# A change to a kernel

A Trainium2 kernel in raw Bass. Each change is traced through the code before it is run; then its result is given, and at the end why.

## The inputs

From the reference program:

~~~python
D_MODEL = 1024
BATCH = 1
SEQ = 1024
DEPTH = 2
GRID_W = 64
CTX_LEN = 256
CONV_WIDTH = 3
D_CONV = 512
N_DIFF_HEADS = 4
DIFF_QK_DIM = 64
DIFF_V_DIM = 128
D_ATTN = N_DIFF_HEADS * DIFF_V_DIM
N_FOURIER_GROUPS = 8
FOURIER_GROUP = D_MODEL // N_FOURIER_GROUPS
D_FF = 4 * D_MODEL
Q_BLOCK = 128
ROPE_BASE = 10000.0
LN_EPS = 1e-6
SUBLN_EPS = 1e-5
DEEPNORM_ALPHA = (2.0 * DEPTH) ** 0.25
DEEPNORM_BETA = (8.0 * DEPTH) ** -0.25
N_EVEN = (DEPTH + 1) // 2
N_ODD = DEPTH // 2
COL_CONV = 3 * D_CONV
COL_Q = N_DIFF_HEADS * 2 * DIFF_QK_DIM
COL_K = N_DIFF_HEADS * 2 * DIFF_QK_DIM
COL_V = D_ATTN
Q0 = COL_CONV
K0 = Q0 + COL_Q
V0 = K0 + COL_K
D_IN = V0 + COL_V
DEPTH_2 = 1
N_META = 16
D_MIX = D_MODEL
D_POOL = D_MIX // 4
POOL_WINDOWS = (2, 4, 8, 16)
POOL_GROUPS = len(POOL_WINDOWS)
POOL_GW = D_POOL // POOL_GROUPS
D_CONV_2 = D_MIX // 4
CONV_K = 31
D_RNN = D_MIX - D_POOL - D_CONV_2
RG_HEADS = 8
RG_HD = D_RNN // RG_HEADS
RG_CONV_K = 4
RG_C = 8.0
D_FF_2 = 4 * D_MODEL
def setup_inputs(seed=0):
    out = dict(first_inputs(seed))
    for name, value in second_inputs(seed + 1).items():
        if name != "x":
            out[name + "_2"] = value
    return out
def setup_inputs(seed=0):
    import zlib
    import numpy as np
    out = dict(_drawn_inputs(seed))
    spreads = {}
    factors = {'ctx': 4.651,
     'ada_b': 4.2,
     'lambda_qk': 8.0,
     'subln_g': 8.0,
     'convb_dw_b_2': 6.079,
     'convb_ln_g_2': 3.813,
     'convb_ln_b_2': 8.0,
     'rg_b_a_2': 31.682,
     'rg_b_x_2': 8.0,
     'pool_scale_2': 3.05}
    for name, (base, spread) in spreads.items():
        noise = np.random.default_rng([zlib.crc32(name.encode()), seed]).standard_normal(out[name].shape)
        drawn = base * np.exp(spread * noise) if base else spread * noise
        out[name] = __import__('jax').numpy.asarray(drawn.astype(out[name].dtype))
    for name, factor in factors.items():
        out[name] = (out[name] * factor).astype(out[name].dtype)
    return out
~~~

## The kernel

This version passes the check below. Parts that the changes do not touch are left out, as marked.

~~~python
import math
from contextlib import ExitStack
import numpy as np
import concourse.bass as bass
from concourse import mybir
P = 128
F32 = mybir.dt.float32
F32R = mybir.dt.float32r
ALU = mybir.AluOpType
ACT = mybir.ActivationFunctionType
AX_X = mybir.AxisListType.X
T = 1024
# ... lines 13 to 25 left out
HEADS = 4
# ... lines 27 to 47 left out
    start, at, groups = {}, 0, []
# ... lines 49 to 58 left out
class Signal:
    def __init__(self, sem, step, of):
        self.sem, self.step, self.of = sem, step, of
        self.count, self.value = 0, {}
    def inc(self, *key):
        self.count += self.step
        if key and key in self.value and self.value[key] != self.count:
            raise ValueError(f"{self.sem} {key} is signalled twice or in another order")
        self.value[key] = self.count
        return self.sem, self.step
    def also(self, *key):
        self.value[key] = self.count
    def at(self, *key):
        if key not in self.value and not self.of.counting:
            raise KeyError(f"{self.sem} {key}")
        return self.sem, self.value.get(key, 0)
    def now(self):
        return self.sem, self.count
class Waits:
    def __init__(self, engine):
        self.engine, self.seen = engine, {}
    def wait_ge(self, sem, value):
        if value > self.seen.get(id(sem), 0):
            self.seen[id(sem)] = value
            self.engine.wait_ge(sem, value)
# ... lines 84 to 93 left out
        for signal, of in self.free[slot]:
# ... lines 95 to 98 left out
    def of(self, *key):
        return self.where.get(key, 0)
# ... lines 101 to 106 left out
    def __init__(self, pieces, after=None, gate=None, zero=False, size=UNIT, ada=None, att=None):
        self.pieces, self.after, self.gate, self.zero = pieces, after, gate, zero
        self.size, self.ada, self.att = size, ada, att
        self.spot, self.before, self.left_by = None, [], ()
class Kernel:
# ... lines 112 to 129 left out
    def place(self, name, at, shape, dtype=F32):
        return self.nc.alloc_sbuf_tensor_at(name, shape, dtype, offset=self.base + at)
    def allocate(self):
        self.base = (self.nc.sbuf_base + 31) // 32 * 32
        self.col_at, self.col_groups, n_cols = vector_columns()
        at = 0
# ... lines 136 to 148 left out
        self.small = sb("small", [P, N_SMALL, 16])
# ... lines 150 to 185 left out
        self.prob0 = [place(f"prob0{i}", h_at + i * row, [P, KEYS]) for i in range(2)]
        self.prob1 = [place(f"prob1{i}", h_at + (2 + i) * row, [P, KEYS]) for i in range(2)]
        self.PT = [place(f"PT{i}", h_at + (4 + i) * row, [P, KEYS // P, P]) for i in range(2)]
        self.prob0.append(place("prob02", u_at + 40 * KB, [P, KEYS]))
# ... lines 190 to 236 left out
        self.banks, self.act_temp, self.stages, self.smalls = Ring(8), Ring(3), Ring(4), Ring(N_SMALL)
        self.rings = [self.banks, self.act_temp, self.stages, self.smalls]
# ... lines 239 to 246 left out
        self.act_done, self.normed = s("act_done"), s("normed")
        self.ada_row_ok = s("ada_row_ok")
        self.consts_ok, self.cols_ok, self.lam_ok = s("consts_ok"), s("cols_ok"), s("lam_ok")
        self.step, self.measured, self.scaled = s("dve_step"), s("measured"), s("scaled")
        self.ada_x_ok, self.mod_ok, self.lo, self.gated_ok = s("ada_x_ok"), s("mod_ok"), s("lo"), s("gated_ok")
        self.h_added, self.gate_spread = s("h_added"), s("gate_spread")
        self.dve_done, self.zeroed, self.dve_hat = s("dve_done"), s("zeroed"), s("dve_hat")
        self.dve_gained, self.folded = s("dve_gained"), s("folded")
        self.ident_ok, self.pool_gained = s("ident_ok"), s("pool_gained")
        self.pool_step, self.pool_done, self.att_lo = s("pool_step"), s("pool_done"), s("att_lo")
        self.pool_gated, self.pool_folded, self.pool_lo = s("pool_gated"), s("pool_folded"), s("pool_lo")
# ... lines 258 to 270 left out
        at = self.col_at[name] + i
# ... lines 272 to 276 left out
    def plan_units(self):
# ... lines 278 to 314 left out
        both = lambda what, h: [(what, h, c) for c in range(NCH)]
# ... lines 316 to 384 left out
        counts = (("q", 4), ("k", 4), ("v", 4), ("conv", 12), ("att", 24), ("mix", 8), ("mlp0", 64), ("table", 4),
                  ("fout", 8), ("mlp1", 64), ("in2", 14), ("small", 1), ("rg", 1), ("out2", 8), ("mlp2", 64))
        self.first, at = {}, 0
# ... lines 388 to 396 left out
    def place_units(self):
        conv, mix, fout, in2 = (self.first[name] for name in ("conv", "mix", "fout", "in2"))
        slots = dict(zip(range(mix, mix + 8), (0, 1, 2, 3, 4, 0, 1, 2)))
# ... lines 400 to 404 left out
        for u in self.units:
# ... lines 406 to 412 left out
            if u.att or u.ada or u.s < mix:
                u.page = ring % N_RAW
            else:
                if u.s == mix:
# ... lines 417 to 431 left out
            if not u.ada and not u.att and u.s >= mix:
                left[hi] = left[lo] = [("done", u.s)]
        for u in self.split[:mix]:
# ... lines 435 to 473 left out
        u.before = [("product", (name, blk - 1), "6")] if blk and (what, j) == ("u", 1) else left[hi] + (left[lo] if early else [])
# ... lines 475 to 490 left out
    def low_done(self, s):
        return (self.pool_lo if self.first["mix"] <= s < self.first["mix"] + GATED else self.lo).at("w", s)
    def wait_left(self, on, ends):
        for kind, *of in ends:
# ... lines 495 to 500 left out
            else:
                on.wait_ge(*(self.att_lo.at("w", of[0].s) if of[0].att else self.low_done(of[0].s)))
# ... lines 503 to 505 left out
    on = Waits(sp)
    a, at = k.a, 0
# ... lines 508 to 552 left out
    before = {4: 0, 5: 1, 6: 4, 7: 6}
# ... lines 554 to 560 left out
def dve_ada(k, dve, on, u, acc):
# ... lines 562 to 575 left out
    else:
        on.wait_ge(*k.ada_x_ok.at(layer, part, i - 1))
        dve.scalar_tensor_tensor(acc, u.raw, c, acc, ALU.mult, ALU.add).then_inc(*k.ada_x_ok.inc(layer, part, i))
# ... lines 579 to 585 left out
def dve_mod(k, dve, on, layer, part, conds=1):
# ... lines 587 to 590 left out
    one = 1.0 if part in (1, 4) else 0.0
    for cond, mod in enumerate((k.mod[:, layer], k.mod_ctx)[:conds]):
        m = dve.scalar_tensor_tensor(mod[:, KT * part:KT * part + KT], ps[:, cond], one, bias,
                                     ALU.add, ALU.add)
# ... lines 595 to 602 left out
def dve_gate_row(k, dve, on, layer, which):
    col = 24 * which + 16
    on.wait_ge(*k.mod_ok.at(layer, col // 8))
    on.wait_ge(*k.lo.now())
# ... lines 607 to 621 left out
def dve_measure(k, dve, on, src, rows, width, rms, *key):
    n = k.smalls.take(on, key)
    s = k.small[:, n, :]
# ... lines 625 to 628 left out
    on.wait_ge(*k.step.now())
    m = dve.bn_aggr(s[0:rows, 12:14], s[0:rows, 0:6 * parts])
    if rms:
        m.then_inc(*k.step.inc())
        on.wait_ge(*k.step.now())
        m = dve.tensor_scalar(s[0:rows, 13:14], s[0:rows, 12:13], s[0:rows, 12:13], s[0:rows, 13:14], ALU.mult, ALU.add)
    m.then_inc(*k.measured.inc(*key))
def act_root(k, act, on, rows, *key):
    s = k.small[0:rows, k.smalls.of(*key), :]
    on.wait_ge(*k.measured.at(*key))
    act.activation(s[:, 14:15], s[:, 13:14], ACT.Sqrt, bias=k.eps[0:rows, 0:1]).then_inc(*k.rooted.inc(*key))
def dve_scale(k, dve, on, rows, rms, *key):
    s = k.small[0:rows, k.smalls.of(*key), :]
    on.wait_ge(*k.rooted.at(*key))
    m = dve.reciprocal(s[:, 15:16], s[:, 14:15])
    if not rms:
        m.then_inc(*k.step.inc())
        on.wait_ge(*k.step.now())
        m = dve.tensor_scalar(s[:, 14:15], s[:, 12:13], s[:, 15:16], -1.0, ALU.mult, ALU.mult)
    m.then_inc(*k.scaled.inc(*key))
def scale_bias(k, rows, rms, *key):
    s = k.small[0:rows, k.smalls.of(*key), :]
# ... lines 651 to 682 left out
def pool_start(k, pool, on):
    pool.memset(k.ident[:], 0.0).then_inc(*k.pool_step.inc())
    on.wait_ge(*k.pool_step.now())
# ... lines 686 to 693 left out
def act_start(k, act, on):
# ... lines 695 to 700 left out
    def hat(t):
        src, dst, _ = token_tile(k, t)
        act_root(k, act, on, P, "x", t)
        scale, bias = scale_bias(k, P, False, "x", t)
        on.wait_ge(*k.scaled.at("x", t))
# ... lines 706 to 714 left out
    act.activation(k.lam[:, 2:4], k.lam[:, 0:2], ACT.Exp).then_inc(*k.act_done.inc("lam"))
# ... lines 716 to 719 left out
def dve_start(k, dve, on):
# ... lines 721 to 724 left out
    at = 0
# ... lines 726 to 734 left out
    on.wait_ge(*k.step.now())
    dve.tensor_reduce(k.lam[:, 0:2], pairs, AX_X, ALU.add).then_inc(*k.lam_ok.inc("sums"))
    on.wait_ge(*k.act_done.at("lam"))
    dve.tensor_tensor(k.lam[:, 4:5], k.lam[:, 3:4], k.lam[:, 2:3], ALU.subtract).then_inc(*k.step.inc())
    on.wait_ge(*k.step.now())
    dve.tensor_scalar(k.lam[:, 4:5], k.lam[:, 4:5], -LAM_INIT, None, ALU.add).then_inc(*k.lam_ok.inc())
# ... lines 741 to 759 left out
def pe_turn_chunk(k, pe, on, stage, c, src, ready, groups=range(KT)):
# ... lines 761 to 776 left out
def dve_turn_chunk(k, dve, on, stage, c, between=None):
# ... lines 778 to 864 left out
def act_project(k, act, on):
    on.wait_ge(*k.mod_ok.at(0, 0))
    scale, shift = (lambda i: k.mod[:, 0, 8 + i:9 + i]), (lambda i: k.mod[:, 0, i:i + 1])
# ... lines 868 to 877 left out
    def rope(what, h, c):
        on.wait_ge(*k.up_done.at("project", (what, h), c))
        n = take_stage(k, on, what, h, c)
        act.activation(k.stage[n][:], k.bank("up", "project", (what, h), c), ACT.Copy,
# ... lines 882 to 923 left out
def dve_project(k, dve, on):
    swap = [(i + 16) % 32 for i in range(32)]
    sw, xcos = k.temp[3], k.temp[4]
    def rope(what, h, c):
# ... lines 928 to 932 left out
        on.wait_ge(*k.dve_done.now())
        dve.stream_shuffle(sw[:], st[:], swap).then_inc(*k.step.inc())
        dve.tensor_tensor(xcos[:], st[:], k.rope_cos[:, s], ALU.mult)
        on.wait_ge(*k.step.now())
        dve.tensor_tensor(sw[:], sw[:], k.rope_sin[:, s], ALU.mult).then_inc(*k.step.inc())
        on.wait_ge(*k.step.now())
        dve.tensor_tensor(st[:], sw[:], xcos[:], ALU.add).then_inc(*k.dve_done.inc(what, h, c))
# ... lines 940 to 963 left out
    for i in range(4):
        cv = k.cv[i % 2]
        for part in range(3):
            m = 3 * i + part
            for c in range(NCH):
                s = slice(c * CH, (c + 1) * CH)
                x = k.bank("up", "project", ("conv", m), c)
                on.wait_ge(*k.up_done.at("project", ("conv", m), c))
                if part == 1:
                    on.wait_ge(*k.taken.at("conv", m - 1, c))
                    dve.tensor_tensor(k.gv[:, 1 + c * CH:1 + (c + 1) * CH], x, k.conv_gc[:, s], ALU.mult).then_inc(
                        *k.dve_done.inc("conv", m, c))
                elif part == 2:
                    n = take_stage(k, on, "conv", i, c)
                    on.wait_ge(*k.step.now())
                    dve.tensor_tensor(k.stage[n][:], x, cv[:, s], ALU.mult).then_inc(*k.dve_done.inc("conv", m, c))
            if part == 1:
                w = [k.columns("conv_w", 4 * tap + i) for tap in range(3)]
                on.wait_ge(*k.dve_done.at("conv", m, 1))
                on.wait_ge(*k.step.now())
                dve.tensor_scalar(cv[:], k.gv[:, 0:T], w[0], None, ALU.mult).then_inc(*k.step.inc())
                for tap in (1, 2):
                    on.wait_ge(*k.step.now())
                    dve.scalar_tensor_tensor(cv[:], k.gv[:, tap:tap + T], w[tap], cv[:], ALU.mult, ALU.add).then_inc(
                        *k.step.inc())
            if m < 7:
                dve_weights(k, dve, on, k.first["conv"] + 5 + m)
            if m in (2, 6):
                dve_mod(k, dve, on, 0, 3 + m // 6)
    dve_mod(k, dve, on, 0, 5)
    dve_gate_row(k, dve, on, 0, 0)
def pool_project(k, pool, on):
    on.wait_ge(*k.ada_summed.at(0, 0))
    pool.dma_start(k.rope_cos[:], k.a["rope_cos"]).then_inc(*k.cos_in.inc())
    pool.dma_start(k.rope_sin[:], k.a["rope_sin"]).then_inc(*k.sin_in.inc())
    def store(dst, src, ready, *key):
        on.wait_ge(*ready.at(*key))
        pool.dma_start(dst, src).then_inc(*k.store[k.stages.of(*key)].inc(*key))
    for c in range(NCH):
        s = slice(c * CH, (c + 1) * CH)
        for i in range(HEADS):
            store(k.d_q[i, :, s], k.stage[k.stages.of("q", i, c)][:], k.dve_done, "q", i, c)
    for h in range(HEADS):
        for c in range(NCH):
            store(k.d_k[h, :, c * CH:(c + 1) * CH], k.stage[k.stages.of("k", h, c)][:], k.dve_done, "k", h, c)
        store(k.d_kc[h], k.stage[k.stages.of("kc", h)][:, 0:CTX], k.taken, "kc", h)
    for t in range(TT + CTT):
        store(k.d_v[t * P:(t + 1) * P, :], k.stage[k.stages.of("v", t)][:], k.taken, "v", t)
    for m in range(12):
        for key in ATT_IN_PROJECT.get(m, ()):
            low_att_unit(k, pool, on, k.att[key])
        if m % 3 == 2:
            for c in range(NCH):
                key = ("conv", m // 3, c)
                on.wait_ge(*k.dve_done.at("conv", m, c))
                pool.dma_start(k.d_conv[m // 3, :, c * CH:(c + 1) * CH], k.stage[k.stages.of(*key)][:]).then_inc(
                    *k.store[k.stages.of(*key)].inc(*key))
T_PARTS = ((0, 4), (4, 4), (8, 2))
T_BANKS = (6, 7, 6)
O_BANK = 7
GATED = 5
STEPS = [(h, qt) for h in range(HEADS) for qt in range(TT)]
def score_columns(k, c):
    return k.psum[:, 3 * c:3 * c + 3, :].rearrange("p b n -> p (b n)")[:, 0:KEYS]
def act_att_unit(k, act, on, u):
    what, h, i = u.att
    KK = k.KK[h % 2]
    on.wait_ge(*k.landed(u))
    k.wait_left(on, u.before)
    if what == "q":
        if h == 0:
            on.wait_ge(*k.up_done.at("v", TT + CTT - 1))
        last = act.copy(k.Q_hi[:, :, i * CH:(i + 1) * CH], u.raw[:].rearrange("p (c n) -> p c n", c=2))
    elif what == "k":
        last = act.copy(KK[:, i, 0:T], u.raw[:])
    else:
        last = act.copy(KK[:, :, T:KEYS], u.raw[:, 0:2 * CTX].rearrange("p (c n) -> p c n", c=2))
    last.then_inc(*k.hi.inc("w", u.s))
def low_att_unit(k, engine, on, u):
    what, h, i = u.att
    KK = k.KK[h % 2]
# ... lines 1045 to 1050 stand in the diff
                                    k.Q_hi[:, :, s].bitcast(F32), ALU.subtract)
    elif what == "k":
        last = engine.tensor_tensor(KK[low, i, 0:T], u.raw[low, :], KK[low, i, 0:T].bitcast(F32), ALU.subtract)
    else:
        last = engine.tensor_tensor(KK[low, :, T:KEYS], u.raw[low, 0:2 * CTX].rearrange("p (c n) -> p c n", c=2),
                                    KK[low, :, T:KEYS].bitcast(F32), ALU.subtract)
    last.then_inc(*k.att_lo.inc("w", u.s))
SCORE_PARTS = ((0, CH), (CH, CH), (T, CTX))
def pe_scores(k, pe, on, i, c):
    h, qt = STEPS[i]
    s = slice(qt * P, (qt + 1) * P)
    for part, (first, n) in enumerate(SCORE_PARTS):
        k.banks.take(on, ("scores", i, c, part), (k.exp_done, (c, i)), slot=3 * c + part)
        out, keys = k.psum[:, 3 * c + part, 0:n], k.KK[h % 2][:, c, first:first + n]
        pe.matmul(out, k.Q_hi[:, c, s], keys, start=True, stop=False)
        m = pe.matmul(out, k.Q_lo[:, c, s], keys, start=False, stop=True)
    m.then_inc(*k.pe_done.inc("scores", c, i))
def pe_turn_weights(k, pe, on, i, part):
    (first, n), b = T_PARTS[part], T_BANKS[part]
    p0 = k.prob0[i % 3]
    k.banks.take(on, ("PT", i, part), (k.hi, ("PT", i, part)), slot=b)
    for j in range(n):
        m = pe.transpose(k.psum[:, b, j * P:(j + 1) * P], p0[:, (first + j) * P:(first + j + 1) * P], k.ident[:])
    m.then_inc(*k.pe_done.inc("PT", i, part))
def pe_weigh_values(k, pe, on, i):
    h, qt = STEPS[i]
    if qt == 0:
        for key in (("x", h, 0), ("v", h, 0)):
            on.wait_ge(*k.landed(k.att[key]))
    k.banks.take(on, ("O", i), (k.dve_done, ("O", i)), slot=O_BANK)
    out = k.psum[:, O_BANK, 0:P]
    for j in range(KEYS // P):
        on.wait_ge(*k.hi.at("PT", i, j // 4))
        m = pe.matmul(out, k.PT[i % 2][:, j, :], k.V[h % 2][:, j * P:(j + 1) * P], start=j == 0, stop=j == KEYS // P - 1)
    m.then_inc(*k.pe_done.inc("O", i))
    for what in ("x", "v"):
        k.freed[k.att[what, h, 0].s] = k.pe_done, ("O", i)
def pe_attention(k, pe, on):
    for i in range(len(STEPS) + 3):
        if i < len(STEPS):
            h, qt = STEPS[i]
            if qt == 0:
                for key in (("q", h, 0), ("k", h, 0), ("k", h, 1), ("x", h, 0)):
                    on.wait_ge(*k.att_lo.at("w", k.att[key].s))
            elif qt == TPC:
# ... lines 1096 to 1102 stand in the diff
            pe_scores(k, pe, on, i, 1)
            k.freed[k.att["q", h, qt // TPC].s] = k.pe_done, ("scores", 1, i)
            for c in range(2):
                k.freed[k.att["k", h, c].s] = k.pe_done, ("scores", 1, i)
        if 0 <= i - 2 < len(STEPS):
            pe_turn_weights(k, pe, on, i - 2, 2)
        if i >= 3:
            pe_weigh_values(k, pe, on, i - 3)
        if i in CONV_TILE_AT:
            tt, first = CONV_TILE_AT[i]
            pe_conv_tile(k, pe, on, tt, (first, first + 1))
    k.banks.n = 6
def units_at_step(i):
    h, qt = i // TT + 1, i % TT
    if qt == 0 and 1 <= i // TT < HEADS:
        return [("q", i // TT, 1)]
    if h >= HEADS:
        return []
    return {1: [("k", h, 0)], 2: [("k", h, 1)], 3: [("x", h, 0)], 5: [("q", h, 0)]}.get(qt, [])
GATES_AT_STEP = {25: 0, 26: 1, 27: 2, 30: 3, 31: 4}
WEIGHTS_AT_STEP = {27: (0,), 28: (1,), 32: (2, 3), 34: (4,)}
CONV_TILE_AT = {32: (0, 0), 33: (1, 3)}
def act_gated_weights(k, act, on, s):
    u = k.split[s]
    on.wait_ge(*k.pool_gated.at(s))
    k.wait_left(on, u.before)
    act_hi(k, act, on, u.hi, u.raw, "w", s)
def pool_gated_weights(k, pool, on, s):
    u = k.split[s]
    k.wait_left(on, u.before)
    on.wait_ge(*k.hi.at("w", s))
    pool.tensor_tensor(u.lo, u.raw, u.hi.bitcast(F32), ALU.subtract).then_inc(*k.pool_lo.inc("w", s))
def act_attention(k, act, on):
    on.wait_ge(*k.up_done.at("project", ("conv", 11), 1))
    on.wait_ge(*k.dve_done.at("conv", 11, 1))
    def turned(i, part):
        if i >= 2:
            on.wait_ge(*k.pe_done.at("O", i - 2))
        on.wait_ge(*k.pe_done.at("PT", i, part))
        first, n = T_PARTS[part]
        act_hi(k, act, on, k.PT[i % 2][:, first:first + n, :].rearrange("p k n -> p (k n)"),
               k.psum[:, T_BANKS[part], 0:n * P], "PT", i, part)
    def exponential(i, c):
        sm = k.small[:, k.smalls.of("softmax", i), :]
        on.wait_ge(*k.measured.at("max", c, i))
        if c == 0:
            dst = k.prob0[i % 3]
            if i >= 3:
                on.wait_ge(*k.pe_done.at("PT", i - 3, 2))
# ... lines 1152 to 1158 stand in the diff
        if 0 <= i - 2 < len(STEPS):
            turned(i - 2, 0)
            turned(i - 2, 1)
        if i < len(STEPS):
# ... lines 1163 to 1168 stand in the diff
            j, c = (i - 4) // 2, (i - 4) % 2
            on.wait_ge(*k.conv_read.at())
            act_hi(k, act, on, k.U_hi[:, c, j, :], k.conv_in[:, j, c * CH:(c + 1) * CH], "u", "conv", c, j)
        for key in units_at_step(i):
            act_att_unit(k, act, on, k.att[key])
        for n in WEIGHTS_AT_STEP.get(i, ()):
            act_gated_weights(k, act, on, k.first["mix"] + n)
        if i >= 4:
            h, qt = STEPS[i - 4]
            on.wait_ge(*k.dve_done.at("O", i - 4))
            on.wait_ge(*k.act_done.now())
            act.activation(k.temp[3][:, 0:P], k.O[qt // TPC][:, qt % TPC, h * P:(h + 1) * P], ACT.Square,
                           accum_out=k.sumsq[:, qt, h:h + 1]).then_inc(*k.act_done.inc("sumsq", i - 4))
def dve_attention(k, dve, on):
    on.wait_ge(*k.up_done.at("project", ("conv", 11), 1))
    def maximum(c, i):
        n = k.smalls.of("softmax", i) if c else k.smalls.take(on, ("softmax", i))
        sm = k.small[:, n, :]
        on.wait_ge(*k.pe_done.at("scores", c, i))
        dve.tensor_reduce(sm[:, c:c + 1], score_columns(k, c), AX_X, ALU.max, negate=True).then_inc(
            *k.measured.inc("max", c, i))
    for i in range(len(STEPS) + 4):
        if i >= 4:
            h, qt = STEPS[i - 4]
            on.wait_ge(*k.pe_done.at("O", i - 4))
            dve.tensor_scalar(k.O[qt // TPC][:, qt % TPC, h * P:(h + 1) * P], k.psum[:, O_BANK, 0:P],
                              k.small[:, k.smalls.of("softmax", i - 4), 4:5], None, ALU.mult).then_inc(
                *k.dve_done.inc("O", i - 4))
        if i < len(STEPS):
# ... lines 1198 to 1204 stand in the diff
            dve.reciprocal(sm[:, 4:6], sm[:, 2:4]).then_inc(*k.scaled.inc("sum", i - 1))
# ... lines 1206 to 1214 stand in the diff
            j, c = (i - 4) // 2, (i - 4) % 2
            dve_lo(k, dve, on, k.U_lo[:, c, j, :], k.conv_in[:, j, c * CH:(c + 1) * CH], k.U_hi[:, c, j, :], "u",
                   "conv", c, j)
def pool_attention(k, pool, on):
    on.wait_ge(*k.up_done.at("project", ("conv", 11), 1))
    for i in range(4):
        for c in range(NCH):
# ... lines 1222 to 1227 stand in the diff
            u = k.unit("mix", GATES_AT_STEP[i])
            on.wait_ge(*k.landed(u))
            on.wait_ge(*k.gate_ok.at(0, 0))
            pool.tensor_tensor(u.raw, u.raw, k.row_gate[:], ALU.mult).then_inc(*k.pool_gated.inc(u.s))
        if i == len(STEPS) + 3:
            x = k.a["x"][0].rearrange("(t p) d -> p t d", p=P)
            on.wait_ge(*k.pe_done.at("O", len(STEPS) - 1))
            for t in range(TT):
                pool.dma_start(k.H[:, t, :], x[:, t, :]).then_inc(*k.h_pool[t].inc("again"))
        for n in WEIGHTS_AT_STEP.get(i, ()):
            pool_gated_weights(k, pool, on, k.first["mix"] + n)
def u_operands(k, first, j, tt):
    s = slice((tt % TPC) * P, (tt % TPC + 1) * P)
    return k.U_hi[:, tt // TPC, first + j, s], k.U_lo[:, tt // TPC, first + j, s]
def a_operands(k, j, tt):
    s = slice(tt * P, (tt + 1) * P)
    return k.A_hi[:, j, s], k.A_lo[:, j, s]
def pe_down_tile(k, pe, on, stage, tt, units, operands, ready, slots=(None, None)):
    banks = [k.banks.take(on, ("down", stage, tt, half), (k.h_added, (stage, tt, half)), slot=slots[half]) for half in range(2)]
    for j, u in enumerate(units):
        on.wait_ge(*k.low_done(u.s))
        ready(j, tt)
        l_hi, l_lo = operands(j, tt)
        for half in range(2):
            s = slice(half * CH, (half + 1) * CH)
            m = three_passes(pe, k.psum[:, banks[half], :], l_hi, l_lo, u.hi[:, s], u.lo[:, s], j == 0, j == FB - 1)
            if j == FB - 1:
                m.then_inc(*k.down_done.inc(stage, tt, half))
    if tt == TT - 1:
        for u in units:
            k.freed[u.s] = k.down_done, (stage, tt, 1)
def dve_down_tile(k, dve, on, stage, tt, alpha, ready):
    for half in range(2):
        on.wait_ge(*k.down_done.at(stage, tt, half))
        ready(tt)
        h = k.H[:, tt, half * CH:(half + 1) * CH]
        acc = k.bank("down", stage, tt, half)
        if alpha == 1.0:
            m = dve.tensor_tensor(h, h, acc, ALU.add)
        else:
            m = dve.scalar_tensor_tensor(h, h, alpha, acc, ALU.mult, ALU.add)
        m.then_inc(*k.h_added.inc(stage, tt, half))
def pe_conv_tile(k, pe, on, tt, slots=(None, None)):
    pe_down_tile(k, pe, on, "mix0", tt, [k.unit("mix", j) for j in range(FB)], lambda j, tt: u_operands(k, 0, j, tt),
                 lambda j, tt: on.wait_ge(*k.lo.at("u", "conv", 1, 3)), slots)
def pe_mix_out(k, pe, on):
    units = [k.unit("mix", j) for j in range(KT)]
    def heads(n):
        c, h = n // HEADS, n % HEADS
        b = k.banks.take(on, ("heads", n), (k.taken, ("heads", n)))
        on.wait_ge(*k.dve_done.at("O normed", c * TPC + TPC - 1))
        for t in range(TPC):
            m = pe.transpose(k.psum[:, b, t * P:(t + 1) * P], k.O[c][:, t, h * P:(h + 1) * P], k.ident[:])
        m.then_inc(*k.turned.inc("heads", n))
    for tt in range(TT):
        if tt in (2, 4):
            for h in range(HEADS):
                heads(h + (tt - 2) * 2)
        if tt >= len(CONV_TILE_AT):
            pe_conv_tile(k, pe, on, tt)
    pe_gate_row(k, pe, on, 0, 1)
    for tt in range(TT):
        pe_down_tile(k, pe, on, "mix1", tt, units[FB:], lambda j, tt: u_operands(k, 4, j, tt),
                     lambda j, tt: on.wait_ge(*k.lo.at("u", "heads", tt // TPC, j)))
        pe_boundary(k, pe, on, BOUNDARY[0], tt)
def act_mix_out(k, act, on):
    ss = k.sumsq[:].rearrange("p t h -> p (t h)")
    on.wait_ge(*k.act_done.at("sumsq", len(STEPS) - 1))
    act.activation(ss, ss, ACT.Sqrt, bias=k.eps[:, 1:2], scale=1.0 / P).then_inc(*k.rooted.inc("sumsq"))
    on.wait_ge(*k.dve_done.at("gain"))
    for n in range(2 * HEADS):
        c, h = n // HEADS, n % HEADS
        t = k.act_temp.take(on, ("heads", n), (k.lo, ("u", "heads", c, h)))
        on.wait_ge(*k.turned.at("heads", n))
        act.activation(k.temp[t][:], k.bank("heads", n), ACT.Copy, scale=k.softplus[:, 7, 0:1]).then_inc(
            *k.taken.inc("heads", n))
        on.wait_ge(*k.taken.at("heads", n))
        act_hi(k, act, on, k.U_hi[:, c, 4 + h, :], k.temp[t][:], "u", "heads", c, h)
    for n in range(5, 9):
        act_weights(k, act, on, k.first["mix"] + n)
# ... lines 1308 to 1310 left out
def dve_mix_out(k, dve, on):
# ... lines 1312 to 1316 left out
    on.wait_ge(*k.step.now())
# ... lines 1318 to 1332 left out
    for n in range(5, 9):
        dve_weights(k, dve, on, k.first["mix"] + n)
# ... lines 1335 to 1339 left out
    def __init__(self, name, down, rows, rms, scale, shift, from_u, fourier=False):
        self.name, self.down, self.rows, self.rms = name, down, rows, rms
        self.scale, self.shift, self.from_u, self.fourier = scale, shift, from_u, fourier
# ... lines 1343 to 1394 left out
        pe_turn_chunk(k, pe, on, b.name, 0, [b.place(k, t) for t in range(TPC)], lambda t: on.wait_ge(*b.hat(k, t)))
def pe_boundary_rest(k, pe, on, b):
    pe_turn_chunk(k, pe, on, b.name, 1, [b.place(k, t) for t in range(TPC, TT)], lambda t: on.wait_ge(*b.hat(k, t)))
def act_hat(k, act, on, b, t):
    if not b.on_vector(t):
        b.place_free(k, on, t)
        scale, bias = scale_bias(k, P, b.rms, b.name, "pre", t)
        on.wait_ge(*k.scaled.at(b.name, "pre", t))
        act.activation(b.place(k, t), k.H[:, t, :], ACT.Identity, bias=bias, scale=scale).then_inc(
            *k.hat_ok.inc(b.name, t))
def act_normed(k, act, on, b, t):
    h = k.H[:, t, :]
    scale, bias = scale_bias(k, P, False, b.name, "post", t)
    on.wait_ge(*k.scaled.at(b.name, "post", t))
# ... lines 1409 to 1506 left out
def dve_gain(k, dve, on, b, t):
    h = k.H[:, t, :]
    mean, scale = k.small[:, k.smalls.of(b.name, "post", t), 12:13], scale_bias(k, P, True, b.name, "post", t)[0]
    on.wait_ge(*k.scaled.at(b.name, "post", t))
# ... lines 1511 to 1513 left out
    on.wait_ge(*k.step.now())
    dve.scalar_tensor_tensor(h, h, scale, k.row_b[:], ALU.mult, ALU.add).then_inc(*k.dve_gained.inc(b.name, t))
# ... lines 1516 to 1525 left out
    scale = lambda which, t: dve_norm_scale(k, dve, on, b, which, t)
# ... lines 1527 to 1584 left out
def dve_boundary(k, dve, on, b, tt):
# ... lines 1586 to 1591 left out
    def hat(t):
        if b.held_back(t) and b.on_vector(t):
            s, bias = scale_bias(k, P, b.rms, b.name, "pre", t)
            b.place_free(k, on, t)
            on.wait_ge(*k.scaled.at(b.name, "pre", t))
            dve.tensor_scalar(b.place(k, t), k.H[:, t, :], s, bias, ALU.mult, ALU.add).then_inc(*k.dve_hat.inc(b.name, t))
# ... lines 1598 to 1643 left out
def pool_boundary(k, pool, on, b):
    for t in range(TT - 2):
# ... lines 1646 to 1650 left out
        on.wait_ge(*k.pool_step.now())
        pool.tensor_tensor(h, h, k.row_b[:], ALU.add).then_inc(*k.pool_gained.inc(b.name, t))
# ... lines 1653 to 1688 left out
    at = k.first[name] + 2 * FB * (blk + 1) + j
# ... lines 1690 to 1727 left out
def pe_products(k, pe, on, stage):
    at = k.banks.n
    for p in PRODUCTS:
        on.wait_ge(*k.lo.at("act", stage, p))
        on.wait_ge(*(k.lo if p in ("1", "2", "6") else k.pool_lo).at("weight", stage, p))
# ... lines 1733 to 1755 left out
def act_first_weights(k, act, on, stage, p):
    name, blk = stage
    downs = [mlp_unit(k, name, blk, "d", j) for j in ((0, 1) if p == "1" else (2, 3))]
    for u in downs:
        on.wait_ge(*(k.pool_gated.at(u.s) if u.gate else k.landed(u)))
# ... lines 1761 to 1799 left out
    at = ADA_LANDS[e]
# ... lines 1801 to 1855 left out
def dve_fold(k, dve, on, stage, j):
    a, total = k.act_page, k.sum_page[:, j]
    on.wait_ge(*k.ada_x_ok.now())
    on.wait_ge(*k.lo.at("a", stage, j))
    on.wait_ge(*k.lo.at("a", stage, j + 2))
    dve.tensor_tensor(total, a[:, j, 1], a[:, j + 2, 1], ALU.add).then_inc(*k.folded.inc(stage, "5", j))
    on.wait_ge(*k.folded.now())
    dve.tensor_tensor(a[:, j, 1], a[:, j, 0], a[:, j, 1], ALU.subtract).then_inc(*k.folded.inc(stage, "7", j))
    on.wait_ge(*k.folded.now())
    dve.tensor_tensor(a[:, j, 0], total, a[:, j, 0], ALU.subtract).then_inc(*k.folded.inc(stage, "6", j))
    on.wait_ge(*k.folded.now())
# ... lines 1867 to 1870 left out
def dve_quarter_tile(k, dve, on, stage, p, t, alpha, ready):
# ... lines 1872 to 1881 left out
    if alpha == 1.0:
        m = dve.tensor_tensor(h, h, acc, ALU.add)
    else:
        m = dve.scalar_tensor_tensor(h, h, alpha, acc, ALU.mult, ALU.add)
# ... lines 1886 to 1944 left out
def pool_products(k, pool, on, name, gate):
    for blk in range(BLOCKS - 1):
        stage = (name, blk)
        b11, b12, b21, b22, n = (k.page[:, 0:2, 0], k.page[:, 0:2, 1], k.page[:, 2:4, 0], k.page[:, 2:4, 1], k.page[:, FB])
        for j in range(FB):
            u = mlp_unit(k, name, blk, "d", j)
            on.wait_ge(*k.landed(u))
            if gate:
                on.wait_ge(*k.gate_ok.at(*gate))
                pool.tensor_tensor(u.raw, u.raw, k.row_gate[:], ALU.mult).then_inc(*k.pool_gated.inc(u.s))
        if gate:
            on.wait_ge(*k.pool_gated.now())
# ... lines 1957 to 1960 left out
        on.wait_ge(*k.pool_folded.now())
        pool.tensor_tensor(n, b22, b11, ALU.subtract).then_inc(*k.pool_folded.inc(stage, "6"))
        on.wait_ge(*k.pool_folded.now())
        pool.tensor_tensor(b12, b22, b12, ALU.subtract).then_inc(*k.pool_folded.inc(stage, "7"))
        on.wait_ge(*k.lo.at("weight", stage, "2"))
        on.wait_ge(*k.pool_folded.now())
        pool.tensor_tensor(b21, b21, n, ALU.subtract).then_inc(*k.pool_folded.inc(stage, "4"))
        on.wait_ge(*k.pool_folded.now())
        for p in ("7", "5", "4", "3"):
            on.wait_ge(*k.hi.at("weight", stage, p))
            pool.tensor_tensor(weight_part(k, p, 1), weight_sum(k, p), weight_part(k, p, 0).bitcast(F32),
                               ALU.subtract).then_inc(*k.pool_lo.inc("weight", stage, p))
# ... lines 1973 to 2000 left out
def pool_folds(k, pool, on):
    for t in range(2):
        on.wait_ge(*k.dve_done.at("odd fold", t))
        pool.tensor_tensor(k.XF[:, t, :], k.XF[:, t, :], k.XF[:, t + ODD_TILES, :], ALU.add).then_inc(
            *k.pool_done.inc("sum", t))
# ... lines 2006 to 2012 left out
        at = t % 2 * CH
# ... lines 2014 to 2084 left out
def act_fourier(k, act, on):
# ... lines 2086 to 2092 left out
    def odds(g):
# ... lines 2094 to 2096 left out
        act.activation(k.odd_hi[:, g], k.bank("odd", g).rearrange("p (a n) -> p a n", a=2), ACT.Copy,
                       scale=k.mod[:, 1, 8 + g:9 + g]).then_inc(*k.hi.inc("odd", g))
    def evens(g):
# ... lines 2100 to 2102 left out
        for n, (src, dst) in enumerate(even_parts(k, 0, g)):
            act.activation(dst, src, ACT.Copy, scale=k.mod[:, 1, 8 + g:9 + g]).then_inc(*k.hi.inc("even", g, n))
# ... lines 2105 to 2111 left out
    at = k.first["fout"]
# ... lines 2113 to 2128 left out
def dve_fourier(k, dve, on):
    x = [k.XF[:, t, :] for t in range(TT)]
    for t in (3, 2):
        on.wait_ge(*k.dve_done.at("odd fold", t))
        dve.tensor_tensor(x[t], x[t], x[t + ODD_TILES], ALU.add).then_inc(*k.dve_done.inc("sum", t))
    on.wait_ge(*k.pool_done.at("sum", 1))
    on.wait_ge(*k.dve_done.at("sum", 2))
    dve.tensor_tensor(x[6], x[1], x[3], ALU.subtract).then_inc(*k.dve_done.inc("even fold", 1, 1))
    dve.tensor_tensor(x[7], x[1], x[3], ALU.add).then_inc(*k.dve_done.inc("even fold", 0, 1))
    dve.tensor_tensor(x[4], x[0], x[2], ALU.subtract).then_inc(*k.dve_done.inc("even fold", 1, 0))
    dve.tensor_tensor(x[5], x[0], x[2], ALU.add).then_inc(*k.dve_done.inc("even fold", 0, 0))
# ... lines 2140 to 2148 left out
    on.wait_ge(*k.step.now())
    on.wait_ge(*k.lo.now())
# ... lines 2151 to 2157 left out
    def evens(g):
        scale = k.mod[:, 1, 8 + g:9 + g]
# ... lines 2160 to 2162 left out
        dve.scalar_tensor_tensor(first, ends, scale, k.shift_sum[:, g, :], ALU.mult, ALU.add).then_inc(*k.step.inc())
        for n, (src, dst) in enumerate(even_parts(k, 1, g)):
            dve.scalar_tensor_tensor(dst, src, scale, even_parts(k, 0, g)[n][1].bitcast(F32), ALU.mult, ALU.subtract)
        on.wait_ge(*k.step.now())
        dve.tensor_copy(e_hi[:, 0, ::2 * P], first).then_inc(*k.step.inc())
        on.wait_ge(*k.step.now())
# ... lines 2169 to 2177 left out
    at = k.first["fout"]
# ... lines 2179 to 2293 left out
def pe_mixers(k, pe, on):
# ... lines 2295 to 2328 left out
    k.freed[k.unit("small").s] = k.pe_done, ("group", 1, 1)
def pe_small(k, pe, on, c):
    small = k.unit("small")
    on.wait_ge(*k.lo.at("w", small.s))
    for j in range(2):
        n = k.banks.take(on, ("pointwise", c, j), (k.lo, ("u", "y", c, 2 + j)))
        for i in range(2):
# ... lines 2336 to 2338 left out
            last = three_passes(pe, k.psum[:, n, :], small.hi[:, s], small.lo[:, s], hi, lo, i == 0, i == 1)
    last.then_inc(*k.pe_done.inc("pointwise", c))
    for i in range(2):
# ... lines 2342 to 2344 left out
        three_passes(pe, k.psum[:, n, :], small.hi[:, i * P:(i + 1) * P], small.lo[:, i * P:(i + 1) * P], hi, lo,
# ... lines 2346 to 2350 left out
        for c, at, size in RG_PARTS:
# ... lines 2352 to 2369 left out
def act_mixers(k, act, on):
    b = BOUNDARY[3]
    at = k.first["in2"]
# ... lines 2373 to 2375 left out
    scale, bias = scale_bias(k, META, True, "meta")
    on.wait_ge(*k.scaled.at("meta"))
    act.activation(k.meta_hat[:], k.meta_raw[:], ACT.Identity, bias=bias, scale=scale).then_inc(*k.hat_ok.inc("meta"))
    def normed_taps():
        for pair in range(TPC):
# ... lines 2381 to 2384 left out
            for i in range(2):
                scale, bias = scale_bias(k, P, False, "dw", 2 * pair + i)
                on.wait_ge(*k.scaled.at("dw", 2 * pair + i))
# ... lines 2388 to 2391 left out
    for m, c in IN2_ORDER:
# ... lines 2393 to 2421 left out
        if m == 1:
            act.activation(sp[0], k.columns("rg_lambda_2", 0, 4), ACT.Abs).then_inc(*k.act_done.inc("abs"))
            on.wait_ge(*k.act_done.at("abs"))
            act.activation(sp[1], sp[0], ACT.Exp, scale=-1.0).then_inc(*k.act_done.inc("softplus"))
# ... lines 2426 to 2444 left out
def act_small(k, act, on, c):
# ... lines 2446 to 2448 left out
    for i in range(2):
        t = k.act_temp.take(on, ("group", i, c), (k.lo, ("u", "y", c, i)))
        on.wait_ge(*k.pe_done.at("group", i, c))
        act.activation(k.temp[t][:], k.bank("group", i, c), ACT.Copy, scale=k.columns("pool_scale_2", i)).then_inc(
# ... lines 2453 to 2455 left out
def act_rg(k, act, on, what, j):
# ... lines 2457 to 2461 left out
        for c, at, size in RG_PARTS:
# ... lines 2463 to 2470 left out
    elif what == "rates":
# ... lines 2472 to 2474 left out
        act.activation(w_a, w_r, ACT.Exp, scale=k.softplus[:, 5, j:j + 1]).then_inc(*k.act_done.inc("exp", j))
        act.activation(w_t, w_r, ACT.Tanh, scale=k.softplus[:, 6, j:j + 1]).then_inc(*k.act_done.inc("tanh", j))
        on.wait_ge(*k.act_done.at("tanh", j))
        act.activation(w_r, w_a, ACT.Square).then_inc(*k.act_done.inc("a", j))
    elif what == "root":
        on.wait_ge(*k.dve_done.at("root", j))
        act.activation(w_r, w_r, ACT.Sqrt).then_inc(*k.act_done.inc("mult", j))
# ... lines 2482 to 2487 left out
    at = k.first["out2"]
# ... lines 2489 to 2503 left out
def dve_mixers(k, dve, on):
    b = BOUNDARY[3]
    at = k.first["in2"]
    on.wait_ge(*k.down_done.at(b.down, TT - 1, 1))
    sp = [k.softplus[:, i, :] for i in range(8)]
    def chain(m):
        m.then_inc(*k.step.inc())
        on.wait_ge(*k.step.now())
    def softplus():
        lam = k.columns("rg_lambda_2", 0, 4)
        on.wait_ge(*k.act_done.at("softplus"))
        chain(dve.tensor_scalar(sp[2], sp[1], 2.0, None, ALU.add))
# ... lines 2516 to 2519 left out
        for n in (17, 15, 13, 11, 9, 7, 5, 3, 1):
            chain(dve.tensor_tensor(sp[4], sp[4], sp[3], ALU.mult))
            chain(dve.tensor_scalar(sp[4], sp[4], 1.0 / n, None, ALU.add))
        chain(dve.tensor_tensor(sp[4], sp[4], sp[2], ALU.mult))
        chain(dve.tensor_scalar(sp[5], lam, -1.0, 0.0, ALU.mult, ALU.max))
        chain(dve.scalar_tensor_tensor(sp[4], sp[4], 2.0, sp[5], ALU.mult, ALU.add))
        chain(dve.tensor_scalar(sp[5], sp[4], -RG_C, None, ALU.mult))
        dve.tensor_scalar(sp[6], sp[4], RG_C, None, ALU.mult).then_inc(*k.dve_done.inc("rates"))
    def pooling(i):
        x_t = pooled_of(k, i)
        s_a, s_b = k.gated
        for of in in2_parts(POOLED + i):
# ... lines 2532 to 2536 left out
        chain(dve.tensor_tensor(s_a[:, 1:TM], x_t[:, 1:TM], x_t[:, 0:TM - 1], ALU.add))
        if i == 0:
            chain(dve.tensor_tensor(s_b[64:P, 3:TM], s_a[64:P, 3:TM], s_a[64:P, 1:TM - 2], ALU.add))
            parts = ((0, s_a, 2), (64, s_b, 4))
        else:
            chain(dve.tensor_tensor(s_b[:, 3:TM], s_a[:, 3:TM], s_a[:, 1:TM - 2], ALU.add))
            chain(dve.tensor_tensor(s_a[:, 7:TM], s_b[:, 7:TM], s_b[:, 3:TM - 4], ALU.add))
            chain(dve.tensor_tensor(s_b[64:P, 15:TM], s_a[64:P, 15:TM], s_a[64:P, 7:TM - 8], ALU.add))
            parts = ((0, s_a, 8), (64, s_b, 16))
        for p0, src, w in parts:
            last = dve.scalar_tensor_tensor(x_t[p0:p0 + 64, META:TM], src[p0:p0 + 64, META:TM], 1.0 / w,
                                            x_t[p0:p0 + 64, META:TM], ALU.mult, ALU.subtract)
# ... lines 2549 to 2552 left out
    for m, c in IN2_ORDER:
# ... lines 2554 to 2579 left out
        if 4 <= m < POOLED:
# ... lines 2581 to 2584 left out
            chain(dve.tensor_scalar(dst[:], k.cx[:, 0:TM], k.columns("rg_conv_w_2", j), k.columns("rg_conv_b_2", j),
                                    ALU.mult, ALU.add))
            for tap in range(1, RG_K):
                last = dve.scalar_tensor_tensor(dst[:], k.cx[:, tap:tap + TM], k.columns("rg_conv_w_2", 4 * tap + j),
                                                dst[:], ALU.mult, ALU.add)
# ... lines 2590 to 2592 left out
        for tap, g in taps(m):
            src, dst, w = k.gated[g], k.dw[g], k.columns("convb_dw_w_2", 2 * tap + g)
            if tap == 0:
                for of in (0, 1, -1):
                    on.wait_ge(*k.dve_done.at("in2", 2 + g, of))
                dve.tensor_scalar(dst[:, 0:T], src[:, 0:T], w, k.columns("convb_dw_b_2", g), ALU.mult,
                                  ALU.add).then_inc(*k.dve_done.inc("tap", 0, g))
                continue
            on.wait_ge(*k.dve_done.at("tap", tap - 1, g))
            dve.scalar_tensor_tensor(dst[:, 0:T], src[:, tap:tap + T], w, dst[:, 0:T], ALU.mult, ALU.add).then_inc(
                *k.dve_done.inc("tap", tap, g))
        dve_weights(k, dve, on, at + 5 + m)
        for raw_of, u in ((at + 11, k.unit("small")), (at + 12, k.unit("rg"))):
# ... lines 2606 to 2639 left out
def dve_rg(k, dve, on, what, j):
# ... lines 2641 to 2643 left out
        for c, at, size in RG_PARTS:
# ... lines 2645 to 2650 left out
    elif what == "root":
        on.wait_ge(*k.act_done.at("a", j))
        dve.scalar_tensor_tensor(w_r, w_r, 1.0, w_t, ALU.add, ALU.mult).then_inc(*k.dve_done.inc("root", j))
    else:
        on.wait_ge(*k.act_done.at("mult", j))
        on.wait_ge(*k.dve_done.at("ix", j))
        dve.tensor_tensor(xc[:], xc[:], w_r, ALU.mult).then_inc(*k.step.inc())
        on.wait_ge(*k.step.now())
        dve.tensor_tensor_scan(w_r, w_a, xc[:], 0.0, ALU.mult, ALU.add).then_inc(*k.step.inc())
        on.wait_ge(*k.step.now())
# ... lines 2661 to 2668 left out
    at = k.first["out2"]
# ... lines 2670 to 2686 left out
def pool_mixers(k, pool, on):
# ... lines 2688 to 2695 left out
    for out in k.gelu_out:
        on.wait_ge(*out.now())
# ... lines 2698 to 2700 left out
def act_finish(k, act, on, tt):
    act_root(k, act, on, P, "final", tt)
    scale, bias = scale_bias(k, P, True, "final", tt)
    on.wait_ge(*k.scaled.at("final", tt))
# ... lines 2705 to 2726 left out
    on = Waits(pe)
# ... lines 2728 to 2738 left out
    on = Waits(act)
# ... lines 2740 to 2752 left out
    on = Waits(dve)
# ... lines 2754 to 2766 left out
    on = Waits(pool)
# ... lines 2768 to 2812 left out
    two, four = 4 * np.arange(P) + 2, 4 * np.arange(P + 1)
# ... lines 2814 to 2839 left out
~~~

## The check

Each version is built for the chip and then run in the instruction-level simulator with its race detector on. The run must end, and the outputs must be finite and agree with the reference within bounds. A version can fail by a data race, a semaphore race, a deadlock, NaN or inf, wrong values, a read of memory that it has not written, or a refusal by the build. The simulator fills memory that was never written with NaN and refuses most reads of bytes that still belong to an earlier tile.

## Change 1, to the kernel above

~~~diff
--- before.py
+++ after.py
@@ -1045,6 +1045,7 @@
     low = slice(64, P)
     on.wait_ge(*k.hi.at("w", u.s))
     on.wait_ge(*k.att_lo.now())
+    on.wait_ge(*k.pool_done.now())
     if what == "q":
         s = slice(i * CH, (i + 1) * CH)
         last = engine.tensor_tensor(k.Q_lo[:, :, s], u.raw[:].rearrange("p (c n) -> p c n", c=2),
@@ -1096,7 +1097,7 @@
                 on.wait_ge(*k.att_lo.at("w", k.att["q", h, 1].s))
             pe_scores(k, pe, on, i, 0)
         if 0 <= i - 2 < len(STEPS):
-            on.wait_ge(*k.dve_done.at("mix", i - 2))
+            on.wait_ge(*k.pool_done.at("mix", i - 2))
             pe_turn_weights(k, pe, on, i - 2, 0)
             pe_turn_weights(k, pe, on, i - 2, 1)
         if i < len(STEPS):
@@ -1152,7 +1153,7 @@
         else:
             dst = k.prob1[i % 2]
             if i >= 2:
-                on.wait_ge(*k.dve_done.at("mix", i - 2))
+                on.wait_ge(*k.pool_done.at("mix", i - 2))
         act.activation(dst[:], score_columns(k, c), ACT.Exp, bias=sm[:, c:c + 1],
                        accum_out=sm[:, 2 + c:3 + c]).then_inc(*k.exp_done.inc(c, i))
     for i in range(len(STEPS) + 4):
@@ -1163,6 +1164,11 @@
             exponential(i, 0)
         if 0 <= i - 2 < len(STEPS):
             turned(i - 2, 2)
+        if 0 <= i - 1 < len(STEPS):
+            p1 = k.prob1[(i - 1) % 2]
+            on.wait_ge(*k.scaled.at("coefficient", i - 1))
+            act.activation(p1[:], p1[:], ACT.Copy, scale=k.small[:, k.smalls.of("softmax", i - 1), 6:7]).then_inc(
+                *k.act_done.inc("p1", i - 1))
         if i < len(STEPS):
             exponential(i, 1)
         if 4 <= i < 12:
@@ -1198,7 +1204,6 @@
             maximum(0, i)
         if 0 <= i - 1 < len(STEPS):
             sm = k.small[:, k.smalls.of("softmax", i - 1), :]
-            p0, p1 = k.prob0[(i - 1) % 3], k.prob1[(i - 1) % 2]
             on.wait_ge(*k.exp_done.at(0, i - 1))
             on.wait_ge(*k.exp_done.at(1, i - 1))
             on.wait_ge(*k.lam_ok.at())
@@ -1206,9 +1211,6 @@
             on.wait_ge(*k.scaled.at("sum", i - 1))
             dve.scalar_tensor_tensor(sm[:, 6:7], sm[:, 5:6], sm[:, 2:3], k.lam[:, 4:5], ALU.mult,
                                      ALU.mult).then_inc(*k.scaled.inc("coefficient", i - 1))
-            on.wait_ge(*k.scaled.at("coefficient", i - 1))
-            dve.scalar_tensor_tensor(p0[:], p1[:], sm[:, 6:7], p0[:], ALU.mult, ALU.add).then_inc(
-                *k.dve_done.inc("mix", i - 1))
         if i < len(STEPS):
             maximum(1, i)
         if 4 <= i < 12:
@@ -1222,6 +1224,13 @@
             on.wait_ge(*k.stored("conv", i, c))
     pool.dma_start(k.conv_in[:], k.d_conv.rearrange("k p t -> p k t")).then_inc(*k.conv_read.inc())
     for i in range(len(STEPS) + 4):
+        if 0 <= i - 1 < len(STEPS):
+            p0, p1 = k.prob0[(i - 1) % 3], k.prob1[(i - 1) % 2]
+            on.wait_ge(*k.att_lo.now())
+            on.wait_ge(*k.pool_gated.now())
+            on.wait_ge(*k.pool_lo.now())
+            on.wait_ge(*k.act_done.at("p1", i - 1))
+            pool.tensor_tensor(p0[:], p0[:], p1[:], ALU.add).then_inc(*k.pool_done.inc("mix", i - 1))
         for key in units_at_step(i):
             low_att_unit(k, pool, on, k.att[key])
         if i in GATES_AT_STEP:
~~~

### Trace

1. Hunks in order.
 - `low_att_unit`: adds a wait on `pool_done.now()`.
 - `pe_attention`: the wait before `pe_turn_weights(i-2, 0)` moves from `dve_done` to `pool_done`, key `("mix", i-2)`.
 - `exponential`, c=1: same swap before writing `prob1[i % 2]`.
 - `act_attention`: new in-place `Copy` of `prob1[(i-1)%2]`, scaled by column 6 of the softmax small; increments `act_done ("p1", i-1)`.
 - `dve_attention`: the multiply-add into p0, its wait on `scaled "coefficient"` and its `dve_done` increment go.
 - `pool_attention`: at the top of each trip, a Pool `tensor_tensor` add p0 += p1 behind four waits; increments `pool_done ("mix", i-1)`.

2. Legality. The activation reads and writes SBUF fp32 [128, KEYS] with a [128,1] scale. `act_mix_out` has the same form, `ACT.Copy, scale=k.softplus[:, 7, 0:1]`, and the Trainium skill on ScalarE gives scale as an immediate or per-partition pointer. The Pool add has three SBUF fp32 operands, `prob0` and `prob1` being placed by `place(...)` with default F32. No PSUM reaches Pool, so the GpSimd ban is not met. Arithmetic: p1*coef rounded, then p0 plus that. Values stay.

3. Does the ACT copy read `prob1` before its own earlier exponential landed? For i=1: exponential(0,1) increments `exp_done(1,0)`; DVE at trip 1 waits `exp_done.at(1, 0)`, then runs the reciprocal, and `scaled ("coefficient", 0)` follows. ACT waits that key before the copy. So exp, DVE, copy form a chain, and column 6 is written by DVE in the same link. Closed by `on.wait_ge(*k.scaled.at("coefficient", i - 1))`.

4. Does Pool read p0 and p1 in order? It waits `act_done ("p1", i-1)`, which follows the coefficient, which follows both `exp_done.at(0, i-1)` and `exp_done.at(1, i-1)`. Both buffers are finished. `act_done` is also raised by "sumsq" on ACT; ACT is strict FIFO by the PSUM page, so p1(i-1), sumsq(i-4), p1(i) arrive in that sequence, and sumsq also waits `act_done.now()`. The count names one increment.

5. Reuse of the buffers. `prob1[0]` at i=2: exponential(2,1) waits mix(0), the last reader; the in-place write p1(0) precedes mix(0). `prob0[0]` at i=3: exponential(3,0) waits `pe_done ("PT", 0, 2)`, and PE waited mix(0) before PT(0,0). At i=29, `prob0[2]` is read by PE only after mix(29). After the loop the H loads cover the prob1 and PT space: Pool waits `pe_done ("O", 31)`, behind PT(31), behind mix(31). Closed.

6. Small slots. The slot of softmax i is read by ACT at trip i+1 (column 6) and by DVE at trip i+4 (column 4). That DVE read waits `pe_done O(i)`, which lies behind PT(i), mix(i) and p1(i). So the new reader ends before the old last reader, and any depth that served the old one serves the new. The removed DVE wait on "coefficient" protected only the removed multiply; column 4 is still covered by the wait on "sum".

7. Deadlock in the steady loop, middle trip i=10.
 - PE: scores(10,0), wait mix(8), PT(8,0), PT(8,1), scores(10,1), PT(8,2), O(7).
 - ACT: turned(8,0), turned(8,1), exp(10,0), turned(8,2), p1(9), exp(10,1) after mix(8).
 - DVE: O(6), max(0,10), coefficient(9), max(1,10).
 - Pool: mix(9), then low units.

 mix(8) is Pool trip 9, needing p1(8) of ACT trip 9, needing coefficient(8) of DVE trip 9, needing max(0,9) and scores(9,0) of PE trip 9. Nothing reaches trip 10. p1(9) needs coefficient(9), behind max(0,10), behind scores(10,0), which is PE's first work and needs only `exp_done(0,9)`. turned(8,2) needs PT(8,2), behind scores(10,1), which needs `exp_done(1,9)` from ACT trip 9. No cycle. First trips: at i=0 there is no mix or p1; at i=1 p1(0) is reached after exp(1,0), and exp(1,1) has no mix wait.

8. Pool is now on the critical path, so can its other work hold up a mix that this work needs? Low units at trip i wait `hi` from ACT trip i, after exp(i,1) needing mix(i-2), Pool trip i-1. At trip 8h the unit `("q", h, 1)` is wanted by PE at 8h+4. Fine.

9. Gates and weights. Gate 0 at Pool trip 25 waits `landed` and `gate_ok`; a stall there now holds mix(25), wanted by PE at 27. Previously ACT needed the gate only at 27. The placing and loading lines for mix units are left out, so the release behind that landing is not visible. The shown trips fit early releases: the last att unit is lowered at trip 24, and gates 3 and 4 (trips 30, 31) come after weights 0 and 1 (27, 28). Weights on Pool use the same `wait_left(on, u.before)` as ACT on the same trip, plus `hi` from ACT's trip. For trip 27, ACT stalls on it before trip 28 anyway, so the release must come from PE at about 27 or earlier; PE 27 needs mix(25), already issued at Pool 26, and Pool 27 issues mix(26) before its weights. At trip 32, weights 2 and 3 come after mix(31), the last one; trip 34 has no mix after it.

10. Tail. PE 32: PT(30) waits mix(30) from Pool 31, before gate 4. The conv tile after it waits low weights 0 to 3, of which 2 and 3 come from Pool 32; Pool 32 first does mix(31), needing p1(31) of ACT 32, after turned(30,2), whose PT(30,2) precedes the conv tile on PE. PE 33 waits mix(31), met. Pool 35 waits O(31), PE 34. All 32 mixes are issued: i-1 runs 0 to 31.

11. Self-waits on Pool: `att_lo.now()`, `pool_gated.now()`, `pool_lo.now()` cover Pool's own earlier outputs in the printed code; at trip 1 the latter two are zero unless something unseen raises them. `pool_done` elsewhere in print is raised only by Pool in `pool_folds`, under key "sum", and read by key. The GPSIMD page warns that consecutive Pool instructions are no barrier between cores; the add is lane by lane, and each new reader waits on its completion semaphore. The new wait in `low_att_unit` asks for the mix issued just before.

12. No printed line still names `dve_done ("mix", ...)`; both readers moved. The riskiest access is ACT's in-place write of `prob1` before Pool's add and the next exponential; `act_done.at("p1", i - 1)` and `pool_done.at("mix", i - 2)` close it. The residual risk is the unseen landing of gated units. The forecast is a pass.

Verdict before the run: it passes the check (chance of passing: 86 in 100).

### Result

The version passed the check. It also gave the right result on a Trainium2 chip.

## Why change 1 passed

A near version failed with a data race:

~~~text
RaceCondition: Serialization hazard (Pool instruction with Q7 core 4 reading SBUF partitions 64-79 then Pool instruction with Q7 core 0 reading SBUF partitions 64-79): the earlier instruction is Pool instruction #55 and engine Pool is only synchronized with Pool instructions through #51 when the current instruction issues; two Q7 cores both reading, or both writing, the same 16 SBUF partitions at the same time can corrupt data and hang the Pool engine (seen on trn2 hardware). Make the Pool engine wait for the earlier instruction's completion before it issues the current one.
Earlier instruction:
[cut]
~~~

From that version to this one:

~~~diff
--- before.py
+++ after.py
@@ -1046,4 +1046,5 @@
     on.wait_ge(*k.hi.at("w", u.s))
     on.wait_ge(*k.att_lo.now())
+    on.wait_ge(*k.pool_done.now())
     if what == "q":
         s = slice(i * CH, (i + 1) * CH)
@@ -1226,4 +1227,7 @@
         if 0 <= i - 1 < len(STEPS):
             p0, p1 = k.prob0[(i - 1) % 3], k.prob1[(i - 1) % 2]
+            on.wait_ge(*k.att_lo.now())
+            on.wait_ge(*k.pool_gated.now())
+            on.wait_ge(*k.pool_lo.now())
             on.wait_ge(*k.act_done.at("p1", i - 1))
             pool.tensor_tensor(p0[:], p0[:], p1[:], ALU.add).then_inc(*k.pool_done.inc("mix", i - 1))
~~~

The place most likely to break is Pool's own queue. The change puts the add `pool.tensor_tensor(p0[:], p0[:], p1[:], ALU.add)` over all partitions among low units that, for "k" and "x", start at partition 64 through `low = slice(64, P)`. Q7 cores count from the operand's start partition, so core 0 of such a low unit works on partitions 64-79, which core 4 serves in the full-width add. Two cores both reading, or both writing, the same 16 partitions at once is the hazard; that rule comes from the message.

The version holds because each kind waits for the other to complete. `on.wait_ge(*k.pool_done.now())` holds a low unit behind the mix just issued. `on.wait_ge(*k.att_lo.now())` before the add holds the mix behind the last low unit.

The near version lacks these waits. Its message has core 4 as the earlier and core 0 as the later reader of 64-79, with Pool synchronized only through #51 while the earlier instruction is #55. That order fits a mix followed by a half-width low unit, so the missing `pool_done.now()` is likely the wait concerned; the message's pair is cut. The reverse order, and the `pool_gated` and `pool_lo` waits, were not run separately.

The remaining data path closes through `act_done.at("p1", i - 1)` and `pool_done.at("mix", i - 2)`.

The trace in hindsight. Step 11 touched the deciding lines without reaching their reason. Its words "the add is lane by lane, and each new reader waits on its completion semaphore" address stale data only; the danger is core 0 of a low unit starting at partition 64 meeting core 4 of the add. It did note that the new wait covers "the mix issued just before", which is the line that closes this.

Step 9 is right at "the last att unit is lowered at trip 24": `units_at_step(24)` gives `("q", 3, 1)`, and later trips give none. Step 5 is off at "After the loop the H loads": `if i == len(STEPS) + 3:` puts them in the last trip of Pool's loop, behind the wait it names, so its conclusion stands.

Step 9 leaned on the left-out landing and placing lines; the pass settles that doubt for the simulator. The chip run also gave the right result.

To carry over. When a change adds a Pool instruction among others whose operands start at a different partition, check that each waits for the other's completion, even with no shared data, because Q7 cores are counted from the operand's start.
